# A change to a kernel

A Trainium2 kernel in raw Bass. Each change is traced through the code before it is run; then its result is given, and at the end why.

## The inputs

From the reference program:

~~~python
D_MODEL = 1024
BATCH = 1
SEQ = 512
DEPTH = 2
DEC_BATCH = 1
DEC_SEQ = 32
PAST_LEN = 256
CHUNK = 64
PLE_DIM = 256
EPS = 1e-6
GM_CHUNK = 128
GM_GROUPS = 8
GM_DIM = D_MODEL
GM_GDIM = GM_DIM // GM_GROUPS
SSM_HEADS = 16
SSM_HEAD_DIM = 64
SSM_DIM = SSM_HEADS * SSM_HEAD_DIM
SSM_GROUPS = 2
SSM_STATE = 128
SSM_CONV = 4
SSM_CONV_DIM = SSM_DIM + 2 * SSM_GROUPS * SSM_STATE
RET_HEADS = 8
RET_DK = 128
RET_DV = 256
RET_QK = RET_HEADS * RET_DK
RET_V = RET_HEADS * RET_DV
ROPE_BASE = 10000.0
D_FF = 2816
FFN_CONV = 3
IN0 = 2 * GM_DIM + SSM_DIM + SSM_CONV_DIM + SSM_HEADS
MIX0 = GM_DIM + SSM_DIM
IN1 = 2 * RET_QK + 2 * RET_V
SPLIT0 = (GM_DIM, 2 * GM_DIM, 2 * GM_DIM + SSM_DIM, 2 * GM_DIM + SSM_DIM + SSM_CONV_DIM)
SPLIT1 = (RET_QK, 2 * RET_QK, 2 * RET_QK + RET_V)
kernel_name = 'chunk_causal_gmlp_ssd_retention_convffn_step'
~~~

The reference program's inputs, by name, type and shape:

~~~text
x_prompt: float32 [1, 512, 1024]
x_sample: float32 [1, 32, 1024]
state_ssm_conv: float32 [1, 3, 1536]
state_ssm: float32 [1, 16, 64, 128]
state_ret: float32 [1, 8, 128, 256]
state_ffn_conv: float32 [2, 1, 2, 2816]
p_prompt: float32 [2, 1, 512, 256]
p_sample: float32 [2, 1, 32, 256]
norm_mix: float32 [2, 1024]
norm_ffn: float32 [2, 1024]
norm_ple: float32 [2, 1024]
norm_final: float32 [1024]
l0_w_in: float32 [1024, 4624]
gm_v_gain: float32 [1024]
gm_w_s: float32 [8, 128, 128]
gm_b_s: float32 [8, 128]
ssm_conv_w: float32 [4, 1536]
ssm_conv_b: float32 [1536]
ssm_dt_bias: float32 [16]
ssm_a_log: float32 [16]
ssm_d: float32 [16]
ssm_norm: float32 [1024]
l0_w_out: float32 [2048, 1024]
l1_w_in: float32 [1024, 6144]
ret_norm: float32 [2048]
l1_w_out: float32 [2048, 1024]
ffn_w_gate: float32 [2, 1024, 2816]
ffn_w_up: float32 [2, 1024, 2816]
ffn_conv_w: float32 [2, 3, 2816]
ffn_conv_b: float32 [2, 2816]
ffn_w_down: float32 [2, 2816, 1024]
ple_w_gate: float32 [2, 1024, 1024]
ple_w_proj: float32 [2, 256, 1024]
~~~

## The kernel

This version passes the check below. Parts that the changes do not touch are left out, as marked.

~~~python
import numpy as np
P = 128
TP, TS = 512, 32
T = TP + TS
HALF = 256
D = 1024
KD = D // P
D_FF = 2816
FT = D_FF // P
FFN_PARTS = (8, 8, 6)
GROUPS = 8
SH, SP_, SN = 16, 64, 128
XBC = (SH * SP_ + 2 * 2 * SN) // P
RH, RDK, RDV = 8, 128, 256
PAST = 256
CH = 128
NC = TP // CH
# ... lines 18 to 30 left out
    for layer in range(2):
        if layer:
            t += [("heads_a", 30, 8, 1), ("ret_a", 8, 8, 1), ("heads_b", 18, 8, 1), ("ret_b", 8, 8, 1)]
        for part, n in enumerate(FFN_PARTS):
# ... lines 35 to 49 left out
class At:
    def __init__(self, c, k=0, i=None):
        self.c, self.k, self.i = c, k, i
    def __add__(self, n):
        return At(self.c + n, self.k, self.i)
    def __mul__(self, n):
        return At(self.c * n, self.k * n, self.i)
    def div(self, n):
        assert self.k % n == 0
        return At(self.c // n, self.k // n, self.i)
    def mod(self, n):
        assert self.k % n == 0
        return self.c % n
    @property
    def v(self):
        return self.c if self.i is None or not self.k else self.i * self.k + self.c
# ... lines 66 to 77 left out
def build(nc, A, O):
# ... lines 79 to 81 left out
    F = mybir.dt.float32
# ... lines 83 to 87 left out
    PH, NSLABS = phases()
    ORDER = [PH[t[0]] for t in phase_table()]
# ... lines 90 to 97 left out
    DT_GROUP = PH["v"].g0 + KD
    ctx = ExitStack()
    with ctx:
        def sb(name, cols, dt=F):
            return ctx.enter_context(nc.sbuf_tensor(name, [P, cols], dt))
        sems = {}
        def sem(name):
            if name not in sems:
                sems[name] = ctx.enter_context(nc.semaphore(name))
            return sems[name]
        x = sb("x", KD * T)
        op_hi, op_lo = [sb("op0_hi", KD * T, R)], [sb("op0_lo", KD * T, R)]
        early = nc.sbuf_base
        op_hi.append(sb("op1_hi", KD * T, R))
        op_lo.append(sb("op1_lo", KD * T, R))
        ARENA = 15200
        arena = sb("arena", ARENA)
        ssq = sb("ssq", T)
# ... lines 116 to 118 left out
        w_raw = sb("w_raw", RING * SLAB)
        w_hi = sb("w_hi", RING * SLAB, R)
        w_lo = sb("w_lo", RING * SLAB, R)
        vec = sb("vec", NVEC)
        rstd = sb("rstd", T)
        ident = sb("ident", P)
        ones = sb("ones", P)
# ... lines 126 to 132 stand in the diff
        head_rows = sb("head_rows", 3 * SH)
        a_row = sb("a_row", SH)
        conv_state = sb("conv_state", XBC * 3)
        conv_tail = sb("conv_tail", XBC * 6)
        w_dt = sb("w_dt", 8 * SH)
# ... lines 138 to 143 stand in the diff
            def take(self, n):
                v = arena[:, self.at:self.at + n]
                self.at += n
                assert self.at <= ARENA, self.at
                return v
        V_OVER = GROUPS * VT - KD * T
# ... lines 150 to 155 left out
        gain_rows = r.take(D)
# ... lines 157 to 162 left out
        w_spatial, bs_pad = r.take(D), r.take(D)
        dt_t = r.take(T)
        r = Region(temps)
        x_tok, xs, xsd, y_tok, mix = (r.take(n) for n in (D, D, D, D, 2 * 512))
        z_buf = arena[:, temps:temps + 2 * T]
        s_prompt, s_sample = r.take(D), r.take(D)
        (dt_b, da, cs, ecs, dte, etot, p_d) = (r.take(NP_) for _ in range(7))
        ms_v = ssq[:, 0:(NC + 1) * GROUPS]
        ya = sq
# ... lines 172 to 177 left out
        p_proj = r.take(KD * T)
        p_raw = p_proj[:, 0:2 * T]
# ... lines 180 to 182 left out
        dmat = r.take(RH * CH)
        qdec = r.take(RH * CH)
# ... lines 185 to 189 left out
        sc = r.take(NC * CH + TS)
# ... lines 191 to 196 left out
        Q = ctx.enter_context(nc.psum_tensor("Q", [P, 4, 512], F))
# ... lines 198 to 202 left out
        stored = sem("stored")
        def part(buf, n, lo, size, pitch=T):
            if isinstance(n, int):
                return buf[:, n * pitch + lo:n * pitch + lo + size]
            return buf[:, ds((n * pitch + lo).v, size)]
        def col(table, n):
            return vec[:, ds((n + VEC[table]).v, 1)] if not isinstance(n, int) else vec[:, VEC[table] + n:VEC[table] + n + 1]
# ... lines 210 to 213 left out
        def out_prompt(g, rows=P):
            q = g.mod(2)
            return proj[0:rows, 2 * q:2 * q + 2, 0:HALF]
        def out_sample(g, rows=P):
# ... lines 218 to 220 left out
        def nsem(kind):
            return sem("norm_" + kind)
        def ncount(name, kind, n):
            before = NORMS.index(name) * RISES[kind]
            return (n + before).v if isinstance(n, At) else n + before
# ... lines 226 to 246 left out
        def mean_square(pe, name, free=()):
            pe.wait_ge(nsem("ssq"), ncount(name, "ssq", KD))
            for s_, v_ in free:
                pe.wait_ge(s_, v_)
            nc.tensor.matmul(Q[:, 2, 0:HALF], ones[:, :], ssq[:, 0:HALF], start=True, stop=True)
            nc.tensor.matmul(Q[:, 3, 0:HALF + TS], ones[:, :], ssq[:, HALF:T], start=True, stop=True)\
                .then_inc(nsem("ms"), 1)
        def split_high(act, s):
# ... lines 255 to 258 left out
            nc.scalar.activation(w_hi[:, c:c + width], w_raw[:, c:c + width], ACT.Copy).then_inc(w_hi_done, 1)
# ... lines 260 to 266 left out
        def each_ahead(act, ph, body, per=4, peel=0):
            nxt = phase_of(ph.s0 + ph.slabs)
            if nxt is not None and nxt.width == ph.width:
# ... lines 270 to 274 left out
        def act_root(act, name):
            act.wait_ge(nsem("ms"), ncount(name, "ms", 1))
            nc.scalar.activation(rstd_root[:, 0:HALF], Q[:, 2, 0:HALF], ACT.Sqrt, bias=eps[:, 0:1], scale=1.0 / D)
            nc.scalar.activation(rstd_root[:, HALF:T], Q[:, 3, 0:HALF + TS], ACT.Sqrt, bias=eps[:, 0:1],
                                 scale=1.0 / D).then_inc(nsem("root"), 1)
        def dve_rstd(dve, name):
            dve.wait_ge(nsem("root"), ncount(name, "root", 1))
            nc.vector.reciprocal(rstd[:, :], rstd_root[:, :]).then_inc(nsem("rstd"), 1)
            dve.wait_ge(nsem("rstd"), ncount(name, "rstd", 1))
        def act_operand(act, name, n, src):
            gain, ops = NORM[name]
            nc.scalar.activation(part(op_hi[ops], n, 0, T), src, ACT.Copy, scale=col(gain, n))\
                .then_inc(nsem("hi"), 1)
            act_square(act, name, n, src)
        def act_square(act, name, n, src):
            q = n.mod(2)
            if n.k or n.c >= 2:
                act.wait_ge(nsem("ssq"), ncount(name, "ssq", n + -1))
            nc.scalar.activation(sq[:, q * T:(q + 1) * T], src, ACT.Square).then_inc(nsem("sq"), 1)
        def dve_operand(dve, name, n, src):
            gain, ops = NORM[name]
            dve.wait_ge(nsem("hi"), ncount(name, "hi", n + 1))
            nc.vector.scalar_tensor_tensor(out=part(op_lo[ops], n, 0, T), in0=src, scalar=col(gain, n),
                                           in1=part(op_hi[ops], n, 0, T), op0=ALU.mult, op1=ALU.subtract)\
                .then_inc(nsem("lo"), 1)
        def pool_squares(pool, name, before):
            if before:
                pool.wait_ge(nsem("ms"), ncount(before, "ms", 1))
            nc.gpsimd.memset(ssq[:, :], 0.0).then_inc(nsem("zero"), 1)
            pool.wait_ge(nsem("zero"), ncount(name, "zero", 1))
        def pool_square(pool, name, n):
            q = n.mod(2)
            pool.wait_ge(nsem("sq"), ncount(name, "sq", n + 1))
            if n.k or n.c >= 1:
                pool.wait_ge(nsem("ssq"), ncount(name, "ssq", n))
            nc.gpsimd.tensor_tensor(ssq[:, :], ssq[:, :], sq[:, q * T:(q + 1) * T], ALU.add)\
                .then_inc(nsem("ssq"), 1)
# ... lines 312 to 317 left out
        def low_ahead(pool, ph, n):
            s = n + (ph.s0 + RING)
            if n.k or s.c < NSLABS:
                split_low(pool, s)
        block = ctx.enter_context(nc.Block())
# ... lines 323 to 328 stand in the diff
        SSD_SLABS = ((1, None), (2, 3), (4, 5), (6, None), (7, None))
        LAYER = ("n_ffn0", "n_ffn1")
        PLE = ("n_ple0", "n_ple1")
        N_CONSTS = 7
        def heads(eng, head, between, drain=None):
# ... lines 334 to 343 left out
        def _(sp):
            def load(dst, src):
                sp.dma_start(dst, src).then_inc(consts_in, 16)
            def weights(name, done=0):
                ph = PH[name]
                def one(n):
                    s = n + ph.s0
                    slot = s.mod(RING)
                    if s.k or s.c >= RING:
                        sp.wait_ge(w_lo_done, (s + (1 - RING)).v)
                    src = A["w_" + ph.name][ds(n.v, 1), :, :] if n.k else A["w_" + ph.name][n.c:n.c + 1, :, :]
                    sp.dma_start(w_raw[:, slot * SLAB:slot * SLAB + ph.width],
                                 src.rearrange("a p w -> (a p) w")).then_inc(w_loaded[slot], 16)
# ... lines 357 to 359 left out
                else:
                    each(sp, ph.slabs, one)
            def store(dst, src):
                sp.dma_start(dst, src).then_inc(stored, 16)
            def first(n):
                sp.dma_start(w_raw[:, n * SLAB:(n + 1) * SLAB],
                             A["w_v"][n:n + 1, :, :].rearrange("a p w -> (a p) w")).then_inc(w_loaded[n], 16)
            first(0)
            sp.dma_start(vec[:, :], A["vec"]).then_inc(sem("vec_in"), 16)
            for k in range(1, KD, 2):
                sp.dma_start(x[:, k * T:(k + 1) * T], A["x"][:, k * T:(k + 1) * T]).then_inc(sem(f"x_in{k}"), 16)
            first(1)
            load(ones[:, :], A["ones"])
            load(ident[:, :], A["ident"])
            first(2)
            first(3)
            sp.dma_start(gain_rows, A["gain_rows"]).then_inc(sem("gain_in"), 16)
# ... lines 377 to 379 left out
            for dst, name in ((w_spatial, "w_spatial"), (bs_pad, "bs_pad")):
                sp.dma_start(dst, A[name]).then_inc(sem("gm_in"), 16)
            sp.dma_start(s_sample, A["ssm_state"]).then_inc(sem("s_in_loaded"), 16)
# ... lines 383 to 386 left out
            sp.wait_ge(sem("conv_tailed"), XBC)
            store(O["conv_tail"], conv_tail[:, :])
            sp.wait_ge(sem("s_new"), 4 * (NC + 1))
            store(O["ssm_prompt"], s_prompt)
            store(O["ssm_sample"], s_sample)
            for name in ("down00", "gu01"):
                weights(name)
            for layer in range(2):
# ... lines 395 to 400 left out
                    weights("down10")
                    weights("gu11")
                weights(f"down{layer}1")
                weights(f"gu{layer}2")
                weights(f"down{layer}2")
                weights(f"pp{layer}")
# ... lines 407 to 414 stand in the diff
        @block.gpsimd
        def _(pool):
            sub, mul = ALU.subtract, ALU.mult
            def phase(name, job=None, per=4):
                def one(n):
                    low_ahead(pool, PH[name], n)
                    if job:
                        job(n)
                each_ahead(pool, PH[name], one, per)
# ... lines 424 to 428 left out
            phase("v")
            phase("u")
            phase("xbc")
            low_ahead(pool, PH["outa"], At(0))
            def chunk(p, rows):
# ... lines 434 to 438 left out
                nc.gpsimd.tensor_tensor(three(y_tok, SH), three(x_tok, SH),
                                        head_rows[0:rows, 2 * SH:3 * SH].unsqueeze(2).broadcast_to([rows, SH, SP_]),
# ... lines 441 to 444 left out
                nc.gpsimd.tensor_tensor(three(xsd, SH), three(xs, SH),
                                        dte[0:rows, c * SH:(c + 1) * SH].unsqueeze(2).broadcast_to([rows, SH, SP_]),
                                        mul).then_inc(sem("xsd_done"), 1)
            for p in range(NC + 1):
                chunk(p, TS if p == 0 else CH)
                for n in SSD_SLABS[p]:
                    if n is not None:
                        low_ahead(pool, PH["outa"], At(n))
            pool_squares(pool, "n_yb", "n_in")
            phase("z", lambda n: pool_square(pool, "n_yb", n))
            pool_squares(pool, "n_ffn0", "n_yb")
            phase("outb", lambda n: pool_square(pool, "n_ffn0", n))
            for layer in range(2):
                if layer:
                    def head(name, h, h0):
                        for r_ in range(6):
                            n = (h + -h0) * 6 + r_
                            low_ahead(pool, PH[name], n)
# ... lines 463 to 466 left out
                    heads(pool, head, lambda: phase("ret_a"))
                    pool_squares(pool, "n_ffn1", "n_mix1")
                    phase("ret_b", lambda n: pool_square(pool, "n_ffn1", n))
                off = 0
                for part_, nt in enumerate(FFN_PARTS):
                    gu = PH[f"gu{layer}{part_}"]
                    def gated(n, off=off, gu=gu):
# ... lines 474 to 479 left out
                        nc.gpsimd.tensor_tensor(fsgr[:, q * T:(q + 1) * T], fsg[:, q * T:(q + 1) * T], rstd[:, :],
                                                mul).then_inc(sem("f_scaled"), 1)
                    phase(f"gu{layer}{part_}", gated)
                    if part_ == 2:
                        pool_squares(pool, PLE[layer], LAYER[layer])
                        phase(f"down{layer}2", lambda n: pool_square(pool, PLE[layer], n))
                    else:
                        phase(f"down{layer}{part_}")
                    off += nt
# ... lines 489 to 495 stand in the diff
                ins = nc.scalar.activation(dst, src, f, **kw)
                if signal:
                    ins.then_inc(sem(signal), 1)
                return ins
            def phase(name, job=None, per=4, peel=0):
                def one(n):
                    split_ahead(act, PH[name], n)
                    if job:
                        job(n)
                each_ahead(act, PH[name], one, per, peel)
# ... lines 506 to 515 left out
            for k in range(KD):
                act.wait_ge(sem(f"x_in{k}"), 16)
                run(part(op_hi[0], k, 0, T), part(x, k, 0, T), ACT.Copy, scale=col("mix0", k)).then_inc(nsem("hi"), 1)
# ... lines 519 to 525 left out
            run(w_dt_hi[:, :], w_dt[:, :], ACT.Copy, "wdt_hi")
            act.wait_ge(sem("eps_set"), 1)
            act_root(act, "n_in")
# ... lines 529 to 535 left out
            for n in range(KD):
                split_ahead(act, PH["v"], At(n))
                if n < 2:
                    act.wait_ge(sem("v_scaled"), n + 1)
                else:
                    act.wait_ge(tile_read, PH["v"].g0 + n + 1)
# ... lines 542 to 545 left out
            def ya_high(g):
                act.wait_ge(sem("gm_ya"), 2 * g + 2)
                run(part(op_hi[1], g, 0, T), ya[:, (g % 2) * T:(g % 2 + 1) * T], ACT.Copy, "gm_hi")
            for n in range(KD):
                split_ahead(act, PH["u"], At(n))
                if n == 0:
                    v_turn(KD - 1)
                act.wait_ge(tile_read, PH["u"].g0 + n + 1)
# ... lines 554 to 575 left out
            def conv_first(n):
# ... lines 577 to 579 left out
                act.wait_ge(tile_read, PH["xbc"].g0 + n + 1)
                run(conv[:, q * (T + 3):(q + 1) * (T + 3)], xpad[:, at:at + T + 3], ACT.Identity, "x_tap",
                    bias=col("ssm_b", n), scale=col("ssm_w", n))
# ... lines 583 to 601 left out
            def chunk(p, rows):
# ... lines 603 to 624 left out
                for half in range(2):
                    act.wait_ge(sem("y_turned"), 2 * p + half + 1)
                    dst = xbc[:, 4 * half * T:4 * (half + 1) * T].rearrange("p (f t) -> p f t", f=4)
                    src = four(Q[:, half, :])
# ... lines 629 to 631 left out
            def z_job(n):
                q = n.mod(2)
                act.wait_ge(tile_read, (n + (PH["z"].g0 + 1)).v)
# ... lines 635 to 645 left out
            for layer in range(2):
                if layer:
# ... lines 648 to 658 left out
                    def turn4(h):
                        act.wait_ge(sem("r_state"), (h * 5 + 5).v)
                        for name, src in (("ret_prompt", s_hist[:, (NC - 1) * RDV:]), ("ret_sample", s_out)):
                            dst = O[name][ds(h.v, 1), :, :].rearrange("a p e -> (a p) e") if h.k else O[name][h.c, :, :]
                            act.dma_start(dst, src).then_inc(sem("ret_stored"), 16)
# ... lines 664 to 704 left out
                    run(token[:, 1:2], eps[:, :], ACT.Copy, "ret_stored")
                    heads(act, head, lambda: phase("ret_a"), drain)
                    phase("ret_b", updated("n_ffn1", PH["ret_b"].g0))
                    act_root(act, "n_ffn1")
                off = 0
                for part_, nt in enumerate(FFN_PARTS):
                    gu = PH[f"gu{layer}{part_}"]
                    def gate_up(n, off=off, gu=gu):
                        t = n.div(2) + (off + layer * FT)
                        q = n.div(2).mod(2)
                        if n.mod(2) == 0:
# ... lines 716 to 719 left out
                            run(dst, tail[:, :, TS:TS + 2], ACT.Copy, "f_tailed")
# ... lines 721 to 726 left out
                        else:
                            act.wait_ge(tile_read, (n + (gu.g0 + 1)).v)
                            run(part(op_hi[HID[layer]], n.div(2), 0, T), hid[:, q * T:(q + 1) * T], ACT.Copy,
                                "f_hi")
                    phase(gu.name, gate_up, peel=0 if off or layer else 4)
                    if layer == 0 and part_ == 0:
                        act.wait_ge(stored, 16 * 3)
# ... lines 734 to 739 left out
                    if part_ == 2:
                        act.wait_ge(sem(f"p_in{layer}"), 16)
                        run(op_hi[HID[layer]][:, 6 * T:8 * T], p_raw, ACT.Copy, "p_hi")
                        down = PH[f"down{layer}2"]
                        phase(down.name, updated(PLE[layer], down.g0))
                    else:
                        phase(f"down{layer}{part_}")
                    off += nt
                phase(f"pp{layer}")
                act_root(act, PLE[layer])
                nxt = ("n_mix1", "n_out")[layer]
                def gate_job(n):
                    q = n.mod(2)
                    act.wait_ge(tile_read, (n + (PH[f"gate{layer}"].g0 + 1)).v)
                    gt = gate_t[:, q * T:(q + 1) * T]
                    run(gt, gt, ACT.Sigmoid, "g_sig")
                    act.wait_ge(sem("gate_added"), (n + (1 + layer * KD)).v)
# ... lines 757 to 765 stand in the diff
            def mm(out, w, o, start=True, stop=True):
                return nc.tensor.matmul(out, w, o, start=start, stop=stop)
            def phase(name, ops, ready=None, per=4, hook=None, k0=0, start=0):
                ph = PH[name]
                def one(n):
                    slab(pe, ph, n, ops, ready, k0)
                    if hook and not n.k and n.c == 0:
                        hook()
                each(pe, ph.slabs, one, per, peel=4 if hook else 0, least=2)
            def norm(name):
                def hook():
                    mean_square(pe, name)
                return hook
            def v_turn(g):
# ... lines 780 to 784 left out
                if g == 1:
                    pe.wait_ge(nsem("root"), ncount("n_in", "root", 1))
                v = v_buf[:, q * T:(q + 1) * T]
                for c in range(NC):
                    nc.tensor.transpose(Q[:, 2 * q, c * CH:(c + 1) * CH], v[:, c * CH:(c + 1) * CH], ident[:, :])
                nc.tensor.transpose(Q[0:TS, 2 * q + 1, 0:P], v[:, TP:T], ident[:, :]).then_inc(sem("v_turned"), 1)
            def first_slab():
                def one_pass(w, o, j, signal):
                    for k in range(KD):
                        if signal:
                            pe.wait_ge(signal, k + 1)
                        for half in range(2):
                            size = HALF if half == 0 else HALF + TS
                            at = k * T + half * HALF
                            last = mm(proj[:, half, 0:size], w[:, k * P:(k + 1) * P], o[:, at:at + size],
# ... lines 800 to 802 left out
                for _ in range(WARM):
                    mm(Q[:, 3, 0:HALF], rstd[:, 0:P], rstd[:, 0:HALF])
                pe.wait_ge(w_hi_done, 1)
                one_pass(w_hi, op_hi[0], 0, nsem("hi"))
                one_pass(w_hi, op_lo[0], 1, nsem("lo"))
                pe.wait_ge(w_lo_done, 1)
                one_pass(w_lo, op_hi[0], 2, None).then_inc(tile_done, 1)
            assert PH["v"].s0 == 0 and PH["v"].g0 == 0
            for n in range(KD):
                if n == 0:
                    first_slab()
                else:
                    slab(pe, PH["v"], At(n), 0)
                if n == 1:
                    pe.wait_ge(consts_in, 16 * N_CONSTS)
                    mean_square(pe, "n_in")
# ... lines 819 to 832 left out
            def spatial(g):
# ... lines 834 to 837 left out
                bias = bs_pad[:, g * P:(g + 1) * P]
# ... lines 839 to 846 left out
            for n in range(KD):
# ... lines 848 to 859 left out
                elif n == 3:
# ... lines 861 to 863 left out
                    mm(Q[:, 2, 128 + NC * SH:128 + NP_], ones[0:TS, :], da[0:TS, NC * SH:NP_]).then_inc(sem("cs_mm"), 1)
# ... lines 865 to 874 left out
            slab(pe, PH["outa"], At(0), 1, (sem("gm_lo"), 1))
            def chunk(p, rows):
# ... lines 877 to 896 left out
                def rows_of_cs(b):
# ... lines 898 to 901 left out
                    bank = 3 - b % 2
# ... lines 903 to 930 left out
                for g in range(2):
                    mm(Q[0:rows, 2 + g, :], cols(10 + g), state[:, g * 512:(g + 1) * 512]).then_inc(sem("y_off"), 1)
# ... lines 933 to 947 left out
            phase("outb", 1, (nsem("lo"), ncount("n_yb", "lo", 1)), hook=norm("n_yb"))
            for layer in range(2):
                if layer:
# ... lines 951 to 963 left out
                    def turn2(h):
                        pe.wait_ge(sem("r_scd"), (h * 5 + 5).v)
                        for c in range(NC):
                            t = slice(c * CH, (c + 1) * CH)
                            nc.tensor.transpose(Q[:, 0, t], v_t[:, t], ident[:, :])
                            nc.tensor.transpose(Q[:, 3, t], v_t[:, T + c * CH:T + (c + 1) * CH], ident[:, :])
                        for e in range(2):
                            last = nc.tensor.transpose(Q[0:TS, 1, e * P:(e + 1) * P], v_t[:, e * T + TP:(e + 1) * T],
                                                       ident[:, :])
                        last.then_inc(sem("r_vturn"), 1)
                    def turn3(h):
# ... lines 975 to 977 left out
                        for c in range(NC):
                            mm(Q[:, 2 + c // 2, (c % 2) * RDV:(c % 2 + 1) * RDV], k_tok[:, c * RDK:(c + 1) * RDK],
                               rv_tok[:, c * RDV:(c + 1) * RDV])
                        mm(Q[:, 1, 0:RDV], k_tok[0:TS, NC * RDK:], rv_tok[0:TS, NC * RDV:]).then_inc(sem("r_kv"), 1)
                    def turn4(h):
                        pe.wait_ge(sem("r_state"), (h * 5 + 5).v)
                        for c in range(NC):
                            out = Q[:, 2 * (c // 2), (c % 2) * RDV:(c % 2 + 1) * RDV]
                            mm(out, sc[:, c * CH:(c + 1) * CH], rv_tok[:, c * RDV:(c + 1) * RDV], stop=(c == 0))
                            if c:
                                mm(out, qd[:, c * CH:(c + 1) * CH], s_hist[:, (c - 1) * RDV:c * RDV], start=False)
                        out = Q[0:TS, 1, 0:RDV]
                        mm(out, sc[0:TS, TP:T], rv_tok[0:TS, NC * RDV:], stop=False)
                        mm(out, qd[:, TP:T], s_in, start=False).then_inc(sem("r_y"), 1)
                    def turn5(h):
                        pe.wait_ge(sem("r_norm"), (h * 16 + 16).v)
                        for e, bank in ((0, 3), (1, 0)):
                            for c in range(NC):
                                at = c * RDV + e * P
                                nc.tensor.transpose(Q[:, bank, c * CH:(c + 1) * CH], yn[:, at:at + P], ident[:, :])
                        for e in range(2):
                            at = NC * RDV + e * P
                            last = nc.tensor.transpose(Q[:, 1, e * TS:(e + 1) * TS], yn[0:TS, at:at + P],
                                                       ident[0:TS, 0:TS])
                        last.then_inc(sem("r_yturn"), 1)
                    turns = (turn1, turn2, turn3, turn4, turn5)
                    def head(name, h, h0):
                        n = (h + -h0) * 6
                        first = not h.k and h.c == 0
                        for r_ in range(6):
                            if not first and r_ < 5:
                                turns[r_](h + -1)
                            slab(pe, PH[name], n + r_, 1, (nsem("lo"), ncount("n_mix1", "lo", 1)) if first and r_ == 0 else None)
                            if first and r_ == 0:
                                mean_square(pe, "n_mix1")
# ... lines 1013 to 1015 left out
                    heads(pe, head, lambda: phase("ret_a", 0, (sem("r_mlo"), 1)), drain)
                    phase("ret_b", 0, (sem("r_mlo"), 9))
                off = 0
                for part_, nt in enumerate(FFN_PARTS):
                    if part_ == 0:
                        phase(f"gu{layer}0", 1 - HID[layer], (nsem("lo"), ncount(LAYER[layer], "lo", 1)), hook=norm(LAYER[layer]))
                    else:
                        phase(f"gu{layer}{part_}", 1 - HID[layer])
                    phase(f"down{layer}{part_}", HID[layer], (sem("f_lo"), layer * FT + off + 1))
                    off += nt
                pe.wait_ge(sem("p_lo"), layer + 1)
# ... lines 1027 to 1033 stand in the diff
            stt = nc.vector.scalar_tensor_tensor
            dve_rstd(dve, "n_mix1")
            nc.vector.memset(mv, 1.0)
            nc.vector.memset(token[:, 0:1], 0.0).then_inc(sem("r_mix"), 1)
            dve.wait_ge(sem("tables_in"), 16 * 6)
            def table(b, h):
                return b[:, ds((h * CH).v, CH)] if h.k else b[:, h.c * CH:(h.c + 1) * CH]
            def turn1(h):
                over = lambda b: b.unsqueeze(1).broadcast_to([P, NC, CH])
# ... lines 1043 to 1048 left out
                nc.vector.tensor_scalar(k_tok[0:TS, NC * RDK:], Q[0:TS, 1, P:2 * P], col("kdec_s", h)[0:TS, :], None,
# ... lines 1050 to 1053 left out
            def turn3(h):
# ... lines 1055 to 1057 left out
                for c in range(1, NC):
                    dve.wait_ge(sem("r_state"), (h * 5 + c).v)
                    stt(out=s_hist[:, c * RDV:(c + 1) * RDV], in0=s_hist[:, (c - 1) * RDV:c * RDV],
                        scalar=col("g_chunk", h), in1=Q[:, 2 + c // 2, (c % 2) * RDV:(c % 2 + 1) * RDV],
                        op0=mul, op1=add).then_inc(sem("r_state"), 1)
                dve.wait_ge(sem("s_in_ret"), (h * 16 + 16).v)
                stt(out=s_out, in0=s_in, scalar=col("g_sample", h), in1=Q[:, 1, 0:RDV], op0=mul, op1=add)\
                    .then_inc(sem("r_state"), 1)
            def turn4(h):
# ... lines 1067 to 1071 left out
                for c in range(NC + 1):
                    rows = CH if c < NC else TS
                    nc.vector.bn_stats(stats[0:rows, c * 6:(c + 1) * 6], y(c)).then_inc(sem("r_norm"), 1)
                dve.wait_ge(sem("r_norm"), (h * 16 + 5).v)
                nc.vector.memset(token[:, 0:1], 0.0)
                for c in range(NC + 1):
                    rows = CH if c < NC else TS
# ... lines 1079 to 1081 left out
                nc.vector.reciprocal(sd, sd).then_inc(sem("r_norm"), 1)
                dve.wait_ge(sem("r_norm"), (h * 16 + 11).v)
                for c in range(NC + 1):
                    rows = CH if c < NC else TS
                    nc.vector.tensor_scalar(yn[0:rows, c * RDV:(c + 1) * RDV], y(c), mv[0:rows, 2 * c:2 * c + 1],
                                            sd[0:rows, c:c + 1], sub, mul).then_inc(sem("r_norm"), 1)
            def turn5(h, tile):
                dve.wait_ge(sem("r_yturn"), (h + 1).v)
                dve.wait_ge(sem("r_silu"), (h * 2 + 2).v)
                for e, bank in ((0, 3), (1, 0)):
# ... lines 1092 to 1096 left out
                for e in range(2):
                    dve.wait_ge(sem("r_mhi"), (h * 2 + (e + 1)).v)
                    tt(part(op_lo[0], tile + e, 0, T), sq[:, e * T:(e + 1) * T], part(op_hi[0], tile + e, 0, T), sub)\
# ... lines 1100 to 1137 left out
        def _(dve):
            add, sub, mul = ALU.add, ALU.subtract, ALU.mult
            tt = nc.vector.tensor_tensor
            stt = nc.vector.scalar_tensor_tensor
            def scaled(g, dst, signal=None, rows=P, factor=None, f_at=0):
                by = rstd if factor is None else factor
# ... lines 1144 to 1146 left out
                    a.then_inc(sem(signal), 1)
                tt(dst(TP, TS), out_sample(g, rows), by[0:rows, f_at + TP:f_at + T], mul).then_inc(tile_read, 1)
            def add_to_x(g, n):
                dve.wait_ge(tile_done, (g + 1).v)
                tt(two(part(x, n, 0, TP)), out_prompt(g), two(part(x, n, 0, TP)), add)
                tt(part(x, n, TP, TS), out_sample(g), part(x, n, TP, TS), add).then_inc(tile_read, 1)
# ... lines 1153 to 1158 stand in the diff
                dve_operand(dve, "n_in", At(k), part(x, k, 0, T))
            def v_raw(n):
                dve.wait_ge(tile_done, n + 1)
                b = v_buf[:, n * T:(n + 1) * T]
                nc.vector.tensor_copy(two(b[:, 0:TP]), out_prompt(At(n)))
                nc.vector.tensor_copy(b[:, TP:T], out_sample(At(n))).then_inc(tile_read, 1)
            dve.wait_ge(nsem("zero"), 1)
            for k in range(KD):
                q = k % 2
                dve.wait_ge(nsem("sq"), k + 1)
                if k:
                    dve.wait_ge(nsem("ssq"), k)
                tt(ssq[:, :], ssq[:, :], sq[:, q * T:(q + 1) * T], add).then_inc(nsem("ssq"), 1)
            v_raw(0)
            v_raw(1)
            dve_rstd(dve, "n_in")
            for n in range(2):
                b = v_buf[:, n * T:(n + 1) * T]
                dve.wait_ge(tile_read, n + 1)
                tt(b, b, rstd[:, :], mul).then_inc(sem("v_scaled"), 1)
            def v_gain(g):
# ... lines 1180 to 1185 left out
                tt(four(v_tok[:, at:at + TP]), four(Q[:, 2 * q, :]), gain.unsqueeze(1).broadcast_to([P, NC, P]), mul)
# ... lines 1187 to 1208 left out
            spread = lambda row: row.unsqueeze(1).broadcast_to([P, NC + 1, SH])
# ... lines 1210 to 1258 left out
            for n in range(KD):
# ... lines 1260 to 1268 left out
                elif n == 1:
                    dt_bias()
                    dve.wait_ge(sem("gm_root"), 1)
                    nc.vector.reciprocal(ms_v, ms_v).then_inc(sem("gm_rms"), 1)
# ... lines 1273 to 1312 left out
            def chunk(p, rows):
# ... lines 1314 to 1334 left out
                def mixed(b):
# ... lines 1336 to 1339 left out
                    tt(m, m, cb.unsqueeze(1).broadcast_to([rows, 4, rows]), mul).then_inc(sem("mixed"), 1)
# ... lines 1341 to 1394 left out
            for layer in range(2):
# ... lines 1396 to 1403 left out
                for part_, nt in enumerate(FFN_PARTS):
                    gu = f"gu{layer}{part_}"
                    def gate_up(n, off=off, gu=gu):
                        t = n.div(2) + (off + layer * FT)
                        q = n.div(2).mod(2)
                        if n.mod(2) == 0:
# ... lines 1410 to 1419 left out
                            for tap in range(3):
                                dve.wait_ge(sem("f_steps"), (t * 5 + (2 + tap)).v)
                                src = gpad[:, at + tap:at + tap + T + 2]
                                w = col(f"fw{layer}", t + (tap - layer) * FT)
                                if tap == 0:
                                    dve.wait_ge(tile_read, (group(gu, n) + 1).v)
                                    ins = nc.vector.tensor_scalar(acc, src, w, col(f"fb{layer}", t + -layer * FT), mul, add)
                                else:
                                    ins = stt(out=acc, in0=src, scalar=w, in1=acc, op0=mul, op1=add)
                                ins.then_inc(sem("f_steps"), 1)
                        else:
# ... lines 1431 to 1434 left out
                            gate = fsgr[:, q * T:(q + 1) * T]
                            tt(two(h[:, 0:TP]), out_prompt(g_), two(gate[:, 0:TP]), mul)
                            tt(h[:, TP:T], out_sample(g_), gate[:, TP:T], mul).then_inc(tile_read, 1)
# ... lines 1438 to 1453 left out
                def pp_body(n):
                    for m in range(2):
                        g_ = n * 2 + (PH[f"pp{layer}"].g0 + m)
                        f = n * 2 + m
                        dve.wait_ge(tile_done, (g_ + 1).v)
                        nc.vector.tensor_copy(two(part(p_proj, f, 0, TP)), out_prompt(g_))
                        nc.vector.tensor_copy(part(p_proj, f, TP, TS), out_sample(g_)).then_inc(tile_read, 1)
                each(dve, 4, pp_body)
                dve_rstd(dve, PLE[layer])
                nxt = ("n_mix1", "n_out")[layer]
                def gate_body(n):
                    q = n.mod(2)
                    gt = gate_t[:, q * T:(q + 1) * T]
                    scaled(group(f"gate{layer}", n), lambda c, w: gt[:, c:c + w])
                    dve.wait_ge(sem("g_sig"), (n + (1 + layer * KD)).v)
                    tt(gt, gt, part(p_proj, n, 0, T), mul).then_inc(sem("g_mul"), 1)
                    dve.wait_ge(sem("g_mul"), (n + (1 + layer * KD)).v)
                    tt(part(x, n, 0, T), part(x, n, 0, T), gt, add).then_inc(sem("gate_added"), 1)
# ... lines 1472 to 1480 stand in the diff
    import concourse.mybir as mybir
    from concourse.bass_utils import run_bass_kernel_spmd
    a = {k: np.asarray(v) for k, v in inputs.items()}
    def tokens(prompt, sample):
        both = np.concatenate([prompt, sample], 0)
# ... lines 1486 to 1495 left out
    arrays["w_u"], arrays["w_v"] = slabs(w0[:, 0:D], 8), slabs(w0[:, D:2 * D], 8)
    arrays["w_z"] = slabs(w0[:, 2 * D:3 * D], 8)
    arrays["w_xbc"] = slabs(w0[:, 3 * D:3 * D + XBC * P], 8)
    arrays["w_dt"] = w0[:, 3 * D + XBC * P:].reshape(KD, P, SH).transpose(1, 0, 2).reshape(P, -1)
    arrays["w_outa"], arrays["w_outb"] = slabs(a["l0_w_out"][0:D], 8), slabs(a["l0_w_out"][D:], 8)
    q, k, v, g = (slabs(w, 8) for w in (w1[:, 0:D], w1[:, D:2 * D], w1[:, 2 * D:4 * D], w1[:, 4 * D:6 * D]))
# ... lines 1502 to 1504 left out
    arrays["w_ret_a"], arrays["w_ret_b"] = slabs(a["l1_w_out"][0:D], 8), slabs(a["l1_w_out"][D:], 8)
    for layer in range(2):
        off = 0
        for part, nt in enumerate(FFN_PARTS):
# ... lines 1509 to 1516 left out
    t = np.arange(CH)
# ... lines 1518 to 1522 left out
    arrays["qdec"] = np.broadcast_to(qdec, (P, RH * CH)).astype(f32)
# ... lines 1524 to 1528 left out
    scale = f32(RDK) ** f32(-0.5)
    arrays["cos_q"], arrays["sin_q"] = cos.astype(f32), sin.astype(f32)
    arrays["cos_k"], arrays["sin_k"] = (cos * scale).astype(f32), (sin * scale).astype(f32)
    arrays["ident"] = np.eye(P, dtype=f32)
    arrays["ones"] = np.ones((P, P), f32)
    arrays["tri"] = (t[:, None] <= t[None, :]).astype(f32)
    arrays["neg"] = np.where(t[:, None] <= t[None, :], 0.0, -3e38).astype(f32)
    kdec = np.exp(lg[None, :] * (CH - 1.0 - t)[:, None])
# ... lines 1537 to 1547 left out
    rows = np.concatenate([a["ssm_dt_bias"], a["ssm_a_log"], a["ssm_d"]])
# ... lines 1549 to 1560 left out
    A = {n: nc.dram_tensor("in_" + n, v.shape, mybir.dt.float32, kind="ExternalInput").ap() for n, v in arrays.items()}
    O = {n: nc.dram_tensor("out_" + n, s, mybir.dt.float32, kind="ExternalOutput").ap() for n, s in outs.items()}
# ... lines 1563 to 1572 left out
~~~

## The check

Each version is built for the chip and then run in the instruction-level simulator with its race detector on. The run must end, and the outputs must be finite and agree with the reference within bounds. A version can fail by a data race, a semaphore race, a deadlock, NaN or inf, wrong values, a read of memory that it has not written, or a refusal by the build. The simulator fills memory that was never written with NaN and refuses most reads of bytes that still belong to an earlier tile.

## Change 1, to the kernel above

~~~diff
--- before.py
+++ after.py
@@ -126,7 +126,8 @@
         tri = sb("tri", P)
         neg = sb("neg", P)
         sq = sb("sq", 2 * T)
-        eps = sb("eps", 1)
+        eps_pad = sb("eps", 2 * NC + 3)
+        eps = eps_pad[:, 0:1]
         token = sb("token", 2)
         ffn_state = sb("ffn_state", 2 * FT * 2)
         ffn_tail = sb("ffn_tail", 2 * FT * 4)
@@ -138,6 +139,7 @@
         w_dt_hi = sb("w_dt_hi", 8 * SH, R)
         w_dt_lo = sb("w_dt_lo", 8 * SH, R)
         rstd_root = sq[:, 0:T]
+        r_tok, zeros = eps_pad[:, 1:NC + 2], eps_pad[:, NC + 2:2 * NC + 3]
         class Region:
             def __init__(self, at=0):
                 self.at = at
@@ -323,6 +325,8 @@
         NORM = {"n_in": ("mix0", 0), "n_yb": ("ssm_norm", 1), "n_ffn0": ("ffn0", 0), "n_ple0": ("ple0", 0),
                 "n_mix1": ("mix1", 1), "n_ffn1": ("ffn1", 1), "n_ple1": ("ple1", 1)}
         HID = (1, 0)
+        Y_POOL = 3
+        Y_LATE = KD - Y_POOL
         U_FIRST = 4
         WARM = 8
         V_SCALED = {1: (0, 1, 2), 3: (3, 4, 5), 4: (6, 7)}
@@ -407,8 +411,8 @@
                 weights(f"gate{layer}")
             sp.wait_ge(sem("f_tailed"), 2 * FT)
             store(O["ffn_tail"], ffn_tail[:, :])
-            for k in range(KD):
-                sp.wait_ge(sem("y_out"), k + 1)
+            for k in range(Y_POOL, KD):
+                sp.wait_ge(sem("y_out"), k - Y_POOL + 1)
                 store(O["y"][:, k * T:(k + 1) * T], p_proj[:, k * T:(k + 1) * T])
             sp.wait_ge(stored, 16 * (4 + KD))
             sp.wait_ge(sem("gm_v_out"), 16)
@@ -489,7 +493,16 @@
                 phase(f"pp{layer}")
                 nxt = ("n_mix1", "n_out")[layer]
                 pool_squares(pool, nxt, PLE[layer])
-                phase(f"gate{layer}", lambda n: pool_square(pool, nxt, n))
+                if layer == 0:
+                    phase("gate0", lambda n: pool_square(pool, nxt, n))
+            for n in range(KD - 1):
+                low_ahead(pool, PH["gate1"], At(n))
+                pool_square(pool, "n_out", At(n))
+            pool.wait_ge(sem("x_scaled"), Y_POOL)
+            pool.wait_ge(sem("r_copied"), 1)
+            for k in range(Y_POOL):
+                nc.gpsimd.tensor_tensor(p_proj[:, k * T:(k + 1) * T], x[:, k * T:(k + 1) * T], rstd[:, :], mul)\
+                    .then_inc(sem("y_pool"), 1)
         @block.scalar
         def _(act):
             def run(dst, src, f, signal=None, **kw):
@@ -757,9 +770,24 @@
                     if layer == 0:
                         act_operand(act, nxt, n, part(x, n, 0, T))
                     else:
+                        if n.c == KD - 1:
+                            run(token[:, 1:2], eps[:, :], ACT.Sqrt)
                         act_square(act, nxt, n, part(x, n, 0, T))
+                        if n.c < Y_POOL:
+                            act.wait_ge(nsem("sq"), ncount(nxt, "sq", n + 1))
+                            xg = part(x, n, 0, T)
+                            run(xg, xg, ACT.Copy, "x_scaled", scale=col("final", n))
                 phase(f"gate{layer}", gate_job)
-                act_root(act, nxt)
+                if layer == 0:
+                    act_root(act, nxt)
+            act.wait_ge(nsem("ms"), ncount("n_out", "ms", 1))
+            nc.scalar.activation(r_tok, Q[:, 0, 0:NC + 1], ACT.Sqrt, bias=eps[:, 0:1], scale=1.0 / D)                .then_inc(nsem("root"), 1)
+            act.wait_ge(sem("r_spread"), 2)
+            run(rstd[:, 0:TP], Q[:, 3, :], ACT.Copy)
+            run(rstd[:, TP:T], Q[:, 2, 64:64 + TS], ACT.Copy, "r_copied")
+            for k in range(Y_POOL):
+                act.wait_ge(sem("y_pool"), k + 1)
+                act.dma_start(O["y"][:, k * T:(k + 1) * T], p_proj[:, k * T:(k + 1) * T]).then_inc(stored, 16)
             act.wait_ge(sem("ret_stored"), 1 + 32 * RH)
         @block.tensor
         def _(pe):
@@ -1027,7 +1055,24 @@
                 phase(f"pp{layer}", HID[layer], k0=6)
                 mean_square(pe, PLE[layer])
                 phase(f"gate{layer}", 1 - HID[layer], (nsem("lo"), ncount(PLE[layer], "lo", 1)))
-            mean_square(pe, "n_out")
+            def token_sums(src, at):
+                for c in range(NC + 1):
+                    rows = CH if c < NC else TS
+                    mm(Q[0:rows, 0, c:c + 1], src[:, at + c * CH:at + c * CH + rows], ones[:, 0:1], start=False,
+                       stop=False)
+            pe.wait_ge(nsem("ssq"), ncount("n_out", "ssq", KD - 1))
+            pe.wait_ge(sem("zeros_set"), 1)
+            mm(Q[:, 0, 0:NC + 1], ident[:, :], zeros, stop=False)
+            token_sums(ssq, 0)
+            pe.wait_ge(nsem("sq"), ncount("n_out", "sq", KD))
+            token_sums(sq, (KD - 1) % 2 * T)
+            mm(Q[:, 0, 0:NC + 1], ident[:, :], zeros, start=False).then_inc(nsem("ms"), 1)
+            pe.wait_ge(nsem("rstd"), ncount("n_out", "rstd", 1))
+            for bank, at in ((1, 0), (3, 64)):
+                for c in range(NC):
+                    mm(Q[:, bank, c * CH:(c + 1) * CH], r_tok[:, c:c + 1].broadcast_to([P, P]), ident[:, :])
+                mm(Q[:, 2, at:at + TS], r_tok[0:TS, NC:NC + 1].broadcast_to([TS, P]), ident[0:TS, 0:TS])\
+                    .then_inc(sem("r_spread"), 1)
         def retention_dve(dve, scaled, add_to_x, group):
             add, sub, mul = ALU.add, ALU.subtract, ALU.mult
             tt = nc.vector.tensor_tensor
@@ -1153,6 +1198,7 @@
             def group(name, n):
                 return (At(n) if isinstance(n, int) else n) + PH[name].g0
             nc.vector.memset(rstd[:, :], 0.0).then_inc(sem("warm"), 1)
+            nc.vector.memset(zeros, 0.0).then_inc(sem("zeros_set"), 1)
             nc.vector.memset(eps[:, :], EPS).then_inc(sem("eps_set"), 1)
             dve.wait_ge(sem("vec_in"), 16)
             for k in range(KD):
@@ -1472,9 +1518,13 @@
                     if layer == 0:
                         dve_operand(dve, nxt, n, part(x, n, 0, T))
                 each(dve, KD, gate_body)
-            dve_rstd(dve, "n_out")
-            for k in range(KD):
-                stt(out=part(p_proj, k, 0, T), in0=part(x, k, 0, T), scalar=col("final", k), in1=rstd[:, :],
+            dve.wait_ge(nsem("root"), ncount("n_out", "root", 1))
+            nc.vector.reciprocal(r_tok, r_tok).then_inc(nsem("rstd"), 1)
+            dve.wait_ge(sem("r_spread"), 2)
+            for k in range(Y_POOL, KD):
+                stt(out=part(p_proj, k, TP, TS), in0=part(x, k, TP, TS), scalar=col("final", k), in1=Q[:, 2, 0:TS],
+                    op0=mul, op1=mul)
+                stt(out=part(p_proj, k, 0, TP), in0=part(x, k, 0, TP), scalar=col("final", k), in1=Q[:, 1, :],
                     op0=mul, op1=mul).then_inc(sem("y_out"), 1)
 def kernel(**inputs):
     import concourse.bacc as bacc
~~~

### Trace

1. Hunks in order.
- `eps` becomes column 0 of `eps_pad` [128, 11]; `r_tok` is columns 1 to 5, `zeros` columns 6 to 10.
- `Y_POOL` = 3; `Y_LATE` is unused in the printed lines.
- SP stores y only for k = 3..7, on `y_out`.
- Pool unrolls gate1 for seven squares, then makes y 0..2 in `p_proj`, raising `y_pool`.
- ACT preloads Sqrt at n = 7, scales x 0..2 in place (`x_scaled`), writes `r_tok` from Q bank 0, copies banks 3 and 2 to `rstd` (`r_copied`), and stores y 0..2 by DMA.
- PE replaces the last `mean_square` by token sums in bank 0 and spreads into banks 1, 2 and 3 (`r_spread`).
- DVE clears `zeros` (`zeros_set`).
- DVE takes the reciprocal of `r_tok` and makes y 3..7 from PSUM.

2. Slices. NC = 4, so 2*NC+3 = 11 columns: 0, 1:6, 6:11. They are disjoint, and `zeros` and `r_tok` are 5 wide, matching `Q[:, 0, 0:NC + 1]`. The growth is 40 bytes per partition. `eps` as a slice still answers `eps[:, :]` and `eps[:, 0:1]`. DVE writes `zeros` under `zeros_set` and PE waits for it before the first read.

3. Does `n.c` mean the real index in ACT's gate1? In a rolled loop of two trips, `n.c < Y_POOL` would also scale tiles 4 to 6, and `n.c == KD - 1` would never hold. Lines 270 to 274 of `each_ahead`, which choose the form, are left out. The printed part takes a special route when there is no next phase, as for gate1. `low_ahead` tests `s.c < NSLABS` only for static n, so the last slabs need static indices. Four rolled slabs in one trip followed by four static ones would also give n.c = 0..3 and 4..7. This stays a small residue.

4. Pool's loop, n = 0, 3, 6. `low_ahead` precedes `pool_square` as before. The absent n = 7 has `s` past NSLABS, so no split is lost. Each square waits for `sq` n+1 and `ssq` n. Within n_out the `ssq` count ends at 7 rises, and PE waits for `ncount("n_out", "ssq", KD - 1)`, the seventh of them. ACT at n = 7 waits for `ssq` 6. Nothing printed needs an eighth.

5. Square slots. Tile 7 goes to slot 1, columns T..2T. PE waits for `sq` 8 and reads from `(KD - 1) % 2 * T` = T. `ssq` is no longer written then, so no write meets the PE reads.

6. Accumulation in bank 0. The first matmul has start set and writes zeros in columns 0..4 on all 128 partitions. The Trainium skill's PSUM page says such a start clears the bank's bits in the written quadrants, and that later matmuls without it add where the bits are set. Token sums, c = 0: stationary `ssq[:, 0:128]`, moving `ones[:, 0:1]`, out [128, 1]. c = 2: columns 256..383. c = 4: 512..543 into `Q[0:32, 0, 4:5]`. The second call adds tile 7, and the last adds zero and raises `ms`. Rows 32..127 of column 4 hold zero, so their root is sqrt(eps), finite. No other start enters bank 0 between.

7. Root and reciprocal. ACT waits for `ms`, writes `r_tok` with scale 1/D and bias eps, and raises `root`. DVE waits for `root`, inverts in place, raises `rstd`. PE waits for `rstd`. Each link has its increment on the producing instruction.

8. Spread. The stationary operand is `r_tok[:, c]` repeated 128 times, the moving one is `ident`: out[m, n] = r[n], right on every partition. For the sample K = 32, out [128, 32]. Restarts in one bank clear bits, not data, so earlier columns survive. `r_spread` reaches 2 after both copies. The old reader of banks 2 and 3, ACT's `n_ple1` root, precedes this chain.

9. Do ACT and DVE meet in one bank after `r_spread` 2? DVE reads bank 1 and `Q[:, 2, 0:TS]` in each of five trips. ACT reads bank 3 and then `Q[:, 2, 64:64 + TS]`. Prompts are in separate banks. The sample copies are in different columns of bank 2, on the same quadrants, and nothing orders the two engines. The PSUM page says reads against reads of one bank and quadrant by ScalarE and VectorE collide, disjoint columns included. On the chip this is a hazard. The accesses are reads of disjoint bytes, so a detector that asks for a write does not see it. DVE starts with its 32 columns while ACT starts with 512 columns of bank 3. DVE returns to bank 2 after each 512-column prompt operation, though, so an overlap is possible. The question stays open.

10. x in place. For n = 0..2 ACT waits for `sq` n+1, so its square has finished reading, and `gate_added` orders DVE's write before. DVE's y loop begins at 3. Pool waits for `x_scaled` 3. Values: (x * final) * rstd, as before.

11. `rstd`. The first ACT copy has no signal and the second raises `r_copied`. The same page calls the ScalarE queue strict FIFO, and Pool waits for the later one. DVE's old reads of `rstd` in `scaled` precede its reciprocal through `g_sig`, `g_mul` and `gate_added`. `p_proj` tiles 0..2 were last read by DVE before `g_mul`, so Pool's write follows.

12. Operands. DVE's `stt` has one PSUM input, x from SBUF, and a per-partition scalar. Pool touches only SBUF. ACT may read PSUM. On DVE, the sample operation precedes the prompt operation that raises `y_out`. Sqrt is preloaded at n = 7 after the last Sigmoid, and the copies follow.

13. Stores. SP issues 4 + 5 and ACT 3, total 12 = 4 + KD. SP's k = 3 waits for `y_out` 1, k = 7 for 5, and DVE raises it 5 times. ACT waits for `y_pool` 1..3. The last wait demands every increment, so no subset meets it. The early wait for 48 has exactly three stores before it, since `ffn_tail` and y come later.

14. Deadlock walk: ACT finishes gate1, PE sums, ACT root, DVE reciprocal, PE spread, ACT copies, Pool products, ACT stores. No wait points backward.

15. Weighing. The arithmetic, counts and lifetimes close. The one serious fault candidate is step 9, two unordered reads of bank 2, possible rather than certain on every schedule. The riskiest other access is ACT's overwrite of `rstd`, closed by `act.wait_ge(sem("r_spread"), 2)` and the chain behind it. The forecast is a narrow pass, with a bank conflict as the main alternative.

Verdict before the run: it passes the check (chance of passing: 60 in 100).

### Result

The version failed with a data race.

~~~text
PsumBankConflict: PSUM bank conflict (core 0): Activation READ(Q) and the earlier DVE READ(Q) both use PSUM bank 6, partitions 0-31, and nothing orders them: the earlier instruction is DVE instruction #1547 and engine Activation is only synchronized with DVE instructions through #1538.
Prior Instruction I-16408 : DVE TensorScalarPtr out=[dt.float32@arena_set+9772:[[15200, 128], [1, 32]]] in=[dt.float32@x_set+4320:[[4352, 128], [1, 32]], dt.float32@vec_set+55:[[348, 128], [1, 1]], dt.float32@Q_set+1024:[[2048, 128], [1, 32]]] op0=AluOpType.mult reverse0=False op1=AluOpType.mult reverse1=False apply_transpose=False is_tensor_scalar_addr=False is_scalar_tensor_tensor=True is_tensor_tensor_scan=False negate_second_output=False 
Current Instruction I-3598 : ACT Activation out=[dt.float32@rstd_set+512:[[544, 128], [1, 32]]] in=[dt.float32@Q_set+1088:[[2048, 128], [1, 32]], 0, 1, 0] func=ActivationFunctionType.Copy  update:S[r_copied]++1
~~~

## Trying a fix

Step 9 found this: ACT's copy of `Q[:, 2, 64:64 + TS]` (offset 1088) meets DVE's `Q[:, 2, 0:TS]` (offset 1024) in bank 6. DVE #1547 is the k = 7 sample product; #1538 fits the reciprocal. The second sample spread needs a bank DVE leaves alone; bank 0 is free after the root.

~~~diff
--- before.py
+++ after.py
@@ -785,5 +785,5 @@
             act.wait_ge(sem("r_spread"), 2)
             run(rstd[:, 0:TP], Q[:, 3, :], ACT.Copy)
-            run(rstd[:, TP:T], Q[:, 2, 64:64 + TS], ACT.Copy, "r_copied")
+            run(rstd[:, TP:T], Q[:, 0, 0:TS], ACT.Copy, "r_copied")
             for k in range(Y_POOL):
                 act.wait_ge(sem("y_pool"), k + 1)
@@ -1069,8 +1069,8 @@
             mm(Q[:, 0, 0:NC + 1], ident[:, :], zeros, start=False).then_inc(nsem("ms"), 1)
             pe.wait_ge(nsem("rstd"), ncount("n_out", "rstd", 1))
-            for bank, at in ((1, 0), (3, 64)):
+            for bank, side in ((1, 2), (3, 0)):
                 for c in range(NC):
                     mm(Q[:, bank, c * CH:(c + 1) * CH], r_tok[:, c:c + 1].broadcast_to([P, P]), ident[:, :])
-                mm(Q[:, 2, at:at + TS], r_tok[0:TS, NC:NC + 1].broadcast_to([TS, P]), ident[0:TS, 0:TS])\
+                mm(Q[:, side, 0:TS], r_tok[0:TS, NC:NC + 1].broadcast_to([TS, P]), ident[0:TS, 0:TS])\
                     .then_inc(sem("r_spread"), 1)
         def retention_dve(dve, scaled, add_to_x, group):
~~~

After `r_spread` 2 DVE reads only banks 1 and 2, ACT only 3 and 0. PE overwrites bank 0 after `rstd`, which follows `root`, so ACT's root has read the sums and the finished accumulation is no longer needed. `r_spread` still reaches 2 and no space is added. The remaining risk is a fault hidden behind the first: Pool's products, the last stores, or the residue of step 3 about `n.c`. None looks likely. Chance of passing: 88 in 100.

The patched version passed the check.

The pass confirms the tail with the second sample copy in bank 0: both engines' reads are in separate banks, and counts and values hold. It was not run on a chip. The patch cures the fault. It adds no wait and takes nothing of the change back, so ACT's copies and DVE's products may still overlap. The printed tail shows no other shared bank. No hunk was tested alone.

## Why change 1 failed

The deciding rule comes from the message and the Trainium skill's PSUM page: two engines may not touch one bank and quadrant unordered, two reads included, whatever the columns. Before the change DVE's last products took `rstd` from SBUF, so ACT's root was the only PSUM read after the last `mean_square`. A chip would be harmed when the reads overlap: the page gives the error and wrong data for such pairs.

The trace in hindsight. Step 9 found the pair and cited the right rule, then doubted that the check would see it and left the question open: "The accesses are reads of disjoint bytes, so a detector that asks for a write does not see it." No printed text says that the detector asks for a write. The PSUM page includes reads against reads, so the lines that step 9 quotes were enough to forecast a failure.

Step 9 also weighed overlap in time, and step 15 called the fault "possible rather than certain on every schedule". The message complains that "nothing orders them", so missing order decides it, not a particular timing.

Step 8 asked whether bits and data survive when a spread restarts in one bank, and named the old reader, but not which engines read that bank after the spread. The counts that bear on the pass hold: 40 bytes of growth, 7 `ssq` rises within n_out, 12 stores. Step 3's form of gate1 rests on lines left out; the patched version keeps the printed lines there and passes.

To carry over. When a change adds or moves a PSUM access of TensorE, VectorE or ScalarE, list bank and quadrant for it and for the accesses of the other two: unordered accesses of two engines to one bank and quadrant are a conflict, even when both are reads of disjoint columns. A semaphore that both engines wait for does not order their accesses against each other.
